# A change to a kernel

A Trainium2 kernel in Tile for eight cores. Each change is traced through the code before it is run; then its result is given, and at the end why.

## The reference

~~~python
import jax, jax.numpy as jnp
from jax import lax
import numpy as np
D_MODEL = 1024
BATCH = 1
SEQ = 1024
DEPTH = 1
CHUNK = 64
N_HEADS_SB = 8
HEAD_DIM_SB = 64
D_SB = N_HEADS_SB * HEAD_DIM_SB
N_GROUPS_SGU = 8
GROUP_DIM_SGU = 64
D_SGU = N_GROUPS_SGU * GROUP_DIM_SGU
SGU_CHUNK = 128
Q_BLOCK = 128
EPS = 1e-6
IN_WIDTHS = (D_SB, D_SB, D_SB, D_SB, D_SGU, D_SGU, D_SGU, D_MODEL, D_MODEL)
D_IN = 4 * D_SB + 3 * D_SGU + 2 * D_MODEL
kernel_name = 'stickbreak_sgu_gated_hybrid'
def rmsnorm(x, g):
    xf = x.astype(jnp.float32)
    y = xf * lax.rsqrt(jnp.mean(xf * xf, axis=-1, keepdims=True) + EPS)
    return (y * g.astype(jnp.float32)).astype(x.dtype)
def split_points():
    pts, acc = [], 0
    for w in IN_WIDTHS[:-1]:
        acc += w
        pts.append(acc)
    return pts
def stick_breaking_attention(q, k, v):
    b, s, h, dh = q.shape
    scale = dh ** -0.5
    qf = q.astype(jnp.float32).transpose(0, 2, 1, 3) * scale
    kf = k.astype(jnp.float32).transpose(0, 2, 1, 3)
    vf = v.astype(jnp.float32).transpose(0, 2, 1, 3)
    outs = []
    for start in range(0, s, Q_BLOCK):
        end = start + Q_BLOCK
        qb = qf[:, :, start:end]
        kb = kf[:, :, :end]
        vb = vf[:, :, :end]
        z = jnp.einsum('bhqd,bhkd->bhqk', qb, kb)
        t_idx = start + jnp.arange(Q_BLOCK)[:, None]
        s_idx = jnp.arange(end)[None, :]
        before = s_idx < t_idx
        log_keep = jnp.where(before, jax.nn.log_sigmoid(-z), 0.0)
        log_stick = lax.cumsum(log_keep, axis=3, reverse=True) - log_keep
        log_w = jax.nn.log_sigmoid(z) + log_stick
        w = jnp.where(before, jnp.exp(log_w), 0.0)
        outs.append(jnp.einsum('bhqk,bhkd->bhqd', w, vb))
    o = jnp.concatenate(outs, axis=2)
    return o.transpose(0, 2, 1, 3).astype(q.dtype)
def spatial_gating(u, v, ln_g, ln_b, w_s, b_s):
    b, s, g, c = v.shape
    vf = v.astype(jnp.float32)
    mu = jnp.mean(vf, axis=-1, keepdims=True)
    var = jnp.mean(jnp.square(vf - mu), axis=-1, keepdims=True)
    vn = (vf - mu) * lax.rsqrt(var + EPS) * ln_g.astype(jnp.float32) + ln_b.astype(jnp.float32)
    vn = vn.reshape(b, s // SGU_CHUNK, SGU_CHUNK, g, c)
    pos = jnp.arange(SGU_CHUNK)
    mask = (pos[None, :] // CHUNK) <= (pos[:, None] // CHUNK)
    w = jnp.where(mask[None], w_s.astype(jnp.float32), 0.0)
    mixed = jnp.einsum('gts,bnsgc->bntgc', w, vn) + b_s.astype(jnp.float32).T[None, None, :, :, None]
    return u * mixed.reshape(b, s, g, c).astype(u.dtype)
def setup_float32(seed: int = 0) -> dict:
    key = jax.random.key(0)
    ks = jax.random.split(key, 13)
    f32 = jnp.float32
    x = jax.random.normal(ks[0], (BATCH, SEQ, D_MODEL), f32)
    norm_g = 1.0 + 0.1 * jax.random.normal(ks[1], (DEPTH, D_MODEL), f32)
    w_in = jax.random.normal(ks[2], (DEPTH, D_MODEL, D_IN), f32) * D_MODEL ** -0.5
    sgu_ln_g = 1.0 + 0.1 * jax.random.normal(ks[3], (DEPTH, N_GROUPS_SGU, GROUP_DIM_SGU), f32)
    sgu_ln_b = 0.1 * jax.random.normal(ks[4], (DEPTH, N_GROUPS_SGU, GROUP_DIM_SGU), f32)
    w_spatial = jax.random.normal(ks[5], (DEPTH, N_GROUPS_SGU, SGU_CHUNK, SGU_CHUNK), f32) * SGU_CHUNK ** -0.5
    b_spatial = 1.0 + 0.1 * jax.random.normal(ks[6], (DEPTH, N_GROUPS_SGU, SGU_CHUNK), f32)
    w_up_a = jax.random.normal(ks[7], (DEPTH, D_SB, D_MODEL), f32) * D_SB ** -0.5
    w_up_b = jax.random.normal(ks[8], (DEPTH, D_SGU, D_MODEL), f32) * D_SGU ** -0.5
    w_out = jax.random.normal(ks[9], (DEPTH, D_MODEL, D_MODEL), f32) * D_MODEL ** -0.5
    final_norm_g = 1.0 + 0.1 * jax.random.normal(ks[10], (D_MODEL,), f32)
    return {'x': x, 'norm_g': norm_g, 'w_in': w_in, 'sgu_ln_g': sgu_ln_g, 'sgu_ln_b': sgu_ln_b,
            'w_spatial': w_spatial, 'b_spatial': b_spatial, 'w_up_a': w_up_a, 'w_up_b': w_up_b,
            'w_out': w_out, 'final_norm_g': final_norm_g}
def reference_float32(x, norm_g, w_in, sgu_ln_g, sgu_ln_b, w_spatial, b_spatial, w_up_a, w_up_b, w_out, final_norm_g):
    b, s, _ = x.shape
    pts = split_points()
    for l in range(DEPTH):
        h = rmsnorm(x, norm_g[l])
        proj = jnp.einsum('bsd,de->bse', h, w_in[l])
        q, k, v, z_a, u_b, v_b, z_b, g_a, g_b = jnp.split(proj, pts, axis=-1)
        y_a = stick_breaking_attention(
            q.reshape(b, s, N_HEADS_SB, HEAD_DIM_SB),
            k.reshape(b, s, N_HEADS_SB, HEAD_DIM_SB),
            v.reshape(b, s, N_HEADS_SB, HEAD_DIM_SB)).reshape(b, s, D_SB) * jax.nn.silu(z_a)
        y_b = spatial_gating(
            jax.nn.gelu(u_b).reshape(b, s, N_GROUPS_SGU, GROUP_DIM_SGU),
            jax.nn.gelu(v_b).reshape(b, s, N_GROUPS_SGU, GROUP_DIM_SGU),
            sgu_ln_g[l], sgu_ln_b[l], w_spatial[l], b_spatial[l]).reshape(b, s, D_SGU) * jax.nn.silu(z_b)
        p_a = jnp.einsum('bse,ed->bsd', y_a, w_up_a[l])
        p_b = jnp.einsum('bse,ed->bsd', y_b, w_up_b[l])
        merged = jax.nn.sigmoid(g_a) * p_a + jax.nn.sigmoid(g_b) * p_b
        x = x + jnp.einsum('bsd,de->bse', merged, w_out[l])
    return rmsnorm(x, final_norm_g)
_drawn_inputs = setup_float32
def setup_float32(seed=0):
    import zlib
    import numpy as np
    out = dict(_drawn_inputs(seed))
    spreads = {}
    factors = {'sgu_ln_g': 3.47, 'sgu_ln_b': 3.425, 'b_spatial': 2.735}
    for name, (base, spread) in spreads.items():
        noise = np.random.default_rng([zlib.crc32(name.encode()), seed]).standard_normal(out[name].shape)
        drawn = base * np.exp(spread * noise) if base else spread * noise
        out[name] = __import__('jax').numpy.asarray(drawn.astype(out[name].dtype))
    for name, factor in factors.items():
        out[name] = (out[name] * factor).astype(out[name].dtype)
    return out
def setup_inputs():
    return {k: jnp.asarray(v).astype(jnp.bfloat16) for k, v in setup_float32(0).items()}
def reference(**inputs):
    out = reference_float32(**{k: v.astype(jnp.float32) for k, v in inputs.items()})
    return jax.tree.map(lambda v: v.astype(jnp.bfloat16), out)
~~~

## The kernel

This version passes the check below.

~~~python
from contextlib import ExitStack
from concourse import mybir
import concourse.bass as bass
from concourse.libnrt import PhysicalAddress, get_dma_mask_from_physical
from concourse.replica_groups import logical_to_physical_core_id
BF = mybir.dt.bfloat16
F32 = mybir.dt.float32
ACT = mybir.ActivationFunctionType
ALU = mybir.AluOpType
ENG = mybir.EngineType
EPS = 1e-6
def input_shard_spec():
    return {}
def kernel(tc, ins, outs):
    nc = tc.nc
    x, w_in = ins["x"][0], ins["w_in"][0]
    out = outs[0][0]
    mult, add = ALU.mult, ALU.add
    pid = nc.partition_id()
    def after(inst, dep, why):
        tc.add_manual_dep(inst.ins, dep.ins.name, mybir.DependencyInfo(mybir.DependencyClass.Sync, mybir.DependencyReason.DATA), reason=why)
    with (
        tc.sbuf_pool(name="cst", bufs=1) as cst,
        tc.sbuf_pool(name="big", bufs=1) as big,
        tc.sbuf_pool(name="wk", bufs=2) as wk,
        tc.psum_pool(name="psA", bufs=3) as psA,
        ExitStack() as attention_psum,
        ExitStack() as tail_psum,
    ):
        psG = attention_psum.enter_context(tc.psum_pool(name="psG", bufs=1))
        hTo = big.tile([128, 8, 8, 16], BF, name="hTo")
        hT2 = big.tile([128, 2, 8, 512], BF, name="hT")
        hT = [hT2[:, c] for c in range(2)]
        xc_t = big.tile([128, 512], BF, name="xc_t")
        xc_s = big.tile([128, 4], F32, name="xc_s")
        xc_sr = big.tile([128, 8, 4], F32, name="xc_sr")
        yb = big.tile([128, 8, 64], BF, name="yb")
        yb_r = big.tile([128, 8, 64], BF, name="yb_r")
        ya = [big.tile([128, 4, 64], BF, name=f"ya{c}") for c in range(2)]
        ya_p = [big.tile([128, 8, 64], BF, name=f"ya_r{c}") for c in range(2)]
        ya_r = [t[0:64] for t in ya_p]
        fin = [big.tile([128, 256], BF, name=f"fin{i}") for i in range(4)]
        fin_all = hT2[:].rearrange("p c k t -> p (c k t)").rearrange("p (s d) -> p s d", s=8)
        with tc.collective(
            replica_groups=[list(range(8))],
            shared_outs=[hT2[:], xc_sr[:], yb_r[:], ya_r[0], ya_r[1]],
            sems=9,
        ) as cc, tc.manual_schedule(engines={ENG.PE, ENG.Activation, ENG.DVE, ENG.Pool, ENG.SP}):
            xt = big.tile([128, 4, 1024], BF, name="xt")
            xc = big.tile([128, 4, 128], BF, name="xc")
            wqk = big.tile([128, 8, 2, 64], BF, name="wqk")
            wn = big.tile([128, 8, 5, 64], BF, name="wn")
            def load_seg(eng, dst, seg):
                return eng.dma_start(out=dst, in_=w_in[:, bass.ds(pid * 64 + seg * 512, 64)].rearrange("(k p) c -> p k c", p=128))
            ngr = cst.tile([8, 128], BF, name="ngr")
            nc.scalar.dma_start(out=ngr[:], in_=ins["norm_g"][0].rearrange("(k p) -> k p", p=128))
            for b in range(4):
                (nc.scalar if b == 2 else nc.sync).dma_start(out=xt[:, b, :], in_=x[b * 128:(b + 1) * 128, :])
            for k in (0, 4):
                for a in range(2):
                    nc.sync.dma_start(out=wqk[:, k:k + 4, a, :], in_=w_in[k * 128:(k + 4) * 128, bass.ds(pid * 64 + a * 512, 64)].rearrange("(k p) c -> p k c", p=128))
            for s in range(5):
                if s == 0:
                    nc.sync.dma_start(out=xc[:], in_=x[512:1024, bass.ds(pid * 128, 128)].rearrange("(b p) c -> p b c", p=128))
                load_seg(nc.sync, wn[:, :, s, :], s + 2)
            wg = big.tile([128, 8, 2048], BF, name="wg")
            held = []
            wg_src = w_in[:, 3584:5632].rearrange("(k p) c -> p k c", p=128)
            warm = cst.tile([128, 1], F32, name="warm")
            wz = cst.tile([128, 512], BF, name="wz")
            nc.vector.memset(wz[:], 0.0)
            pz = psG.tile([128, 512], F32, name="pz", tag="g1")
            def keep_warm(n):
                for _ in range(n):
                    nc.tensor.matmul(pz[:], wz[:, 0:128], wz[:], start=True, stop=True)
            keep_warm(4)
            ident = cst.tile([128, 128], BF, name="ident")
            nc.gpsimd.memset(ident[:], 1.0)
            nc.gpsimd.affine_select(out=ident[:], in_=ident[:], compare_op=ALU.is_equal, fill=0.0, base=0, pattern=[[-1, 128]], channel_multiplier=1)
            epst = cst.tile([128, 1], F32, name="epst")
            nc.gpsimd.memset(epst[:], EPS)
            phalf = cst.tile([128, 8], F32, name="phalf")
            nc.gpsimd.memset(phalf[:], -0.5)
            m01 = cst.tile([128, 128], BF, name="m01")
            nc.gpsimd.memset(m01[:], 1.0)
            nc.gpsimd.affine_select(out=m01[:], in_=m01[:], compare_op=ALU.is_gt, fill=0.0, base=0, pattern=[[1, 128]], channel_multiplier=-1)
            negtri = cst.tile([128, 128], BF, name="negtri")
            nc.gpsimd.memset(negtri[:], -1.0)
            nc.gpsimd.affine_select(out=negtri[:], in_=negtri[:], compare_op=ALU.is_ge, fill=0.0, base=0, pattern=[[-1, 128]], channel_multiplier=1)
            for t in ya_p:
                nc.gpsimd.memset(t[64:128], 0.0)
            negones = cst.tile([128, 128], BF, name="negones")
            nc.gpsimd.memset(negones[:], -1.0)
            nc.scalar.activation(warm[:], epst[:], ACT.Sqrt)
            gT = cst.tile([128, 8], BF, name="gT")
            pg0 = psA.tile([128, 8], BF, name="pg0", tag="A")
            nc.tensor.transpose(pg0[:], ngr[:], ident[0:8, 0:8])
            nc.vector.tensor_copy(gT[:], pg0[:])
            gX = cst.tile([128, 8, 128], BF, name="gX")
            nc.vector.tensor_copy(gX[:, 0:4, :], gT[:, 0:4].unsqueeze(2).to_broadcast([128, 4, 128]))
            nc.scalar.activation(gX[:, 4:8, :], gT[:, 4:8].unsqueeze(2).to_broadcast([128, 4, 128]), ACT.Copy)
            gO = cst.tile([128, 1], F32, name="gO")
            nc.gpsimd.tensor_copy(gO[:], gT[:, bass.ds(pid, 1)])
            ss = cst.tile([128, 8], F32, name="ss")
            rs = cst.tile([128, 8], F32, name="rs")
            rhi = cst.tile([128, 8], BF, name="rhi")
            rsB = big.tile([128, 1024], F32, name="rsB")
            qT = big.tile([128, 1024], BF, name="qT")
            kT = big.tile([128, 1024], BF, name="kT")
            def square(b, eng):
                junk = wk.tile([128, 1024], BF, name="junk")
                if eng == "act":
                    nc.scalar.activation(junk[:], xt[:, b, :], ACT.Square, accum_out=ss[:, b:b + 1])
                else:
                    nc.vector.scalar_tensor_tensor(junk[:], xt[:, b, :], 1.0, xt[:, b, :], mult, mult, accum_out=ss[:, b:b + 1])
            def x_block(b):
                pt = psA.tile([128, 8, 128], BF, name="pt", tag="A")
                for k in range(8):
                    nc.tensor.transpose(pt[:, k, :], xt[:, b, k * 128:(k + 1) * 128], ident[:])
                nc.vector.tensor_tensor(hT[0][:, :, b * 128:(b + 1) * 128], pt[:], gX[:], mult)
            def row_scale(c):
                b4 = slice(c * 4, c * 4 + 4)
                nc.scalar.activation(rs[:, b4], ss[:, b4], ACT.Sqrt, scale=1.0 / 1024, bias=epst[:])
                nc.vector.reciprocal(rs[:, b4], rs[:, b4])
                nc.vector.tensor_copy(rhi[:, b4], rs[:, b4])
            def row_bcast(c):
                pr = psG.tile([128, 512], F32, name="pr", tag="g2")
                for b in range(4):
                    bb = c * 4 + b
                    nc.tensor.matmul(pr[:, b * 128:(b + 1) * 128], rhi[:, bb:bb + 1].to_broadcast([128, 128]), ident[:], start=True, stop=True)
                return pr
            def qk_mm(c, pq, ks, lo=0, hi=512):
                for k in ks:
                    nc.tensor.matmul(pq[:, lo:hi], wqk[:, k].rearrange("p a c -> p (a c)"), hT[c][:, k, lo:hi], start=(k == 0 and lo == 0), stop=(k == 7), skip_group_check=True)
            def qk_out(c, pq):
                cs = slice(c * 512, (c + 1) * 512)
                nc.vector.scalar_tensor_tensor(qT[0:64, cs], pq[0:64, :], 0.125, rsB[0:64, cs], mult, mult)
                for h in range(2):
                    def odd(t):
                        return t.rearrange("p (n two t) -> p n two t", two=2, t=128)[:, :, h, :]
                    nc.vector.tensor_tensor(odd(kT[h * 64:h * 64 + 64, cs]), odd(pq[64:128, :]), odd(rsB[64:128, cs]), mult)
                nc.vector.tensor_copy(qT[64:128, cs], qT[0:64, cs])
            def own_tile_mm():
                pt = psG.tile([128, 512], BF, name="pt", tag="g1")
                for b in range(4):
                    nc.tensor.transpose(pt[:, b * 128:(b + 1) * 128], xc[:, b, :], ident[:])
                nc.vector.tensor_scalar(xc_t[:], pt[:], gO[:], None, mult)
                cc.remote_dma_broadcast_einops(hT[1], xc_t[:], remote_sem=cc.sems[7], repeat="R p f -> S p R f")
                cc.wait_inc(cc.sems[7], 16, acquire=[hT[1]])
            def own_tile_sums():
                for b in range(4):
                    junk = wk.tile([128, 1024], BF, name="junk")
                    nc.scalar.activation(junk[:, 0:128], xc[:, b, :], ACT.Square, accum_out=xc_s[:, b:b + 1])
                cc.remote_dma_broadcast_einops(xc_sr[:], xc_s[:], remote_sem=cc.sems[8], repeat="R p f -> S p R f")
                cc.wait_inc(cc.sems[8], 16, acquire=[xc_sr[:]])
            lngb = cst.tile([128, 64], BF, name="lngb")
            lnbb = cst.tile([128, 64], BF, name="lnbb")
            wsp = cst.tile([128, 128], BF, name="wsp")
            bsp = cst.tile([128, 1], BF, name="bsp")
            held.append(nc.sync.dma_start(out=wsp[:], in_=ins["w_spatial"][0, bass.ds(pid, 1)].rearrange("o t s -> (o t) s")))
            nc.sync.dma_start(out=lngb[:], in_=ins["sgu_ln_g"][0, bass.ds(pid, 1), :].to_broadcast([128, 64]))
            nc.sync.dma_start(out=lnbb[:], in_=ins["sgu_ln_b"][0, bass.ds(pid, 1), :].to_broadcast([128, 64]))
            nc.sync.dma_start(out=bsp[:], in_=ins["b_spatial"][0, bass.ds(pid, 1)].rearrange("o t -> t o"))
            fg4 = cst.tile([128, 256], BF, name="fg4")
            xo = big.tile([128, 4, 256], BF, name="xo")
            x_own = x.rearrange("(g m p) (h d) -> h m p g d", g=4, m=2, h=4)[:, :, bass.ds(pid * 16, 16)]
            for q in range(4):
                for k in range(0, 8, 4):
                    nc.sync.dma_start(out=wg[:, k:k + 4, q * 512:(q + 1) * 512], in_=wg_src[:, k:k + 4, q * 512:(q + 1) * 512])
                    h, m = q, k // 4
                    if m == 0:
                        nc.sync.dma_start(out=fg4[h * 32:(h + 1) * 32, :], in_=ins["final_norm_g"].rearrange("(h d) -> h d", h=4)[h:h + 1, :].to_broadcast([32, 256]))
                    nc.sync.dma_start(out=xo[h * 32 + m * 16:h * 32 + (m + 1) * 16], in_=x_own[h, m])
            wub = big.tile([128, 4, 1024], BF, name="wub")
            wua = big.tile([128, 4, 1024], BF, name="wua")
            wo = big.tile([128, 8, 1024], BF, name="wo")
            for w, name in ((wub, "w_up_b"), (wua, "w_up_a")):
                for k in (0, 2):
                    nc.sync.dma_start(out=w[:, k:k + 2], in_=ins[name][0].rearrange("(k p) d -> p k d", p=128)[:, k:k + 2])
            wo_src = ins["w_out"][0].rearrange("(k p) d -> p k d", p=128)
            for k in range(2):
                nc.sync.dma_start(out=wo[:, k:k + 1], in_=wo_src[:, k:k + 1])
            tg = big.tile([128, 16, 128], BF, name="tg")
            def gates_mm(q):
                pg = (psG if q == 2 else psA).tile([128, 4, 128], F32, name="pg", tag="g2" if q == 2 else "A")
                for i in range(4):
                    m = q * 4 + i
                    for k in range(8):
                        nc.tensor.matmul(pg[:, i, :], wg[:, k, m * 128:(m + 1) * 128], hTo[:, k].rearrange("p m a -> p (m a)"), start=(k == 0), stop=(k == 7))
                return pg
            raw = big.tile([128, 8, 5, 64], BF, name="raw")
            def nat_mm(b, pn, lo, hi):
                for k in range(8):
                    nc.tensor.matmul(pn[:, lo:hi], hT[b // 4][:, k, b % 4 * 128:(b % 4 + 1) * 128], wn[:, k].rearrange("p a c -> p (a c)")[:, lo:hi], start=(k == 0), stop=(k == 7))
            def nat_out(b, pn):
                nc.vector.tensor_scalar(raw[:, b].rearrange("p a c -> p (a c)"), pn[:], rs[:, b:b + 1], None, mult)
            def nat_block(b):
                pn = (psG if b == 3 else psA).tile([128, 320], F32, name="pn", tag="g0" if b == 3 else "A")
                nat_mm(b, pn, 0, 320)
                nat_out(b, pn)
            groups = [
                [(1, 4, 0), (1, 5, 512), (1, 7, 896)],
                [(0, 0, 0), (0, 1, 512), (0, 3, 896)],
                [(1, 6, 0), (0, 2, 256)],
                [(1, 0, 0), (1, 1, 512)],
                [(1, 2, 0), (1, 3, 512)],
            ]
            gw = [1024, 1024, 512, 1024, 1024]
            gtag = ["g0", "g1", "g2", "g0", "g1"]
            where = {(c, j): (g, off) for g, gr in enumerate(groups) for c, j, off in gr}
            SP = [big.tile([128, gw[g]], BF, name=f"SP{g}") for g in range(5)]
            W = [big.tile([128, gw[g]], BF, name=f"W{g}") for g in range(5)]
            PS = {}
            def tstart(c, j):
                return max(j * 128, c * 512)
            def cols(t, c, j, b0, b1):
                g, off = where[(c, j)]
                o = off - tstart(c, j)
                return t[g][:, o + b0 * 128:o + b1 * 128]
            def phase1(g):
                ps = psG.tile([128, gw[g]], F32, name=f"ps{g}", tag=gtag[g])
                PS[g] = ps
                for c, j, off in groups[g]:
                    t0, t1 = tstart(c, j), (c + 1) * 512
                    half = slice(j % 2 * 64, j % 2 * 64 + 64)
                    nc.tensor.matmul(ps[:, off:off + t1 - t0], kT[half, j * 128:(j + 1) * 128], qT[half, t0:t1], start=(off % 512 == 0), stop=False, skip_group_check=True, tile_position=(j % 2 * 64, 0))
            def softplus(g):
                nc.scalar.activation(SP[g][:], PS[g][:], ACT.Softplus)
            def masks(g):
                for c, j, off in groups[g]:
                    if j * 128 >= c * 512:
                        sl = SP[g][:, off:off + 128]
                        nc.vector.tensor_mul(sl, sl, m01[:])
            R = {}
            def rsum(c, j):
                top, lo = c * 4 + 3, max(j + 2, c * 4)
                n = (top + 1 - lo) * 128
                r = big.tile([128, n], BF, name=f"R{c}_{j}")
                s1 = cols(SP, c, j + 1, lo, top + 1)
                if lo == j + 2:
                    nc.vector.tensor_add(r[:, :128], s1[:, :128], cols(SP, c, j + 2, lo, lo + 1))
                    if n > 128:
                        r1, _ = R[(c, j + 1)]
                        nc.vector.tensor_add(r[:, 128:n], s1[:, 128:n], r1[:, :n - 128])
                else:
                    r1, lo1 = R[(c, j + 1)]
                    assert lo1 == lo
                    nc.vector.tensor_add(r[:], s1, r1[:])
                R[(c, j)] = (r, lo)
            def phase2(g):
                ps = PS[g]
                for c, j, off in groups[g]:
                    top = c * 4 + 3
                    t0, t1 = tstart(c, j), (c + 1) * 512
                    n = t1 - t0
                    mm = []
                    if j < top:
                        lo = max(j + 1, c * 4)
                        if j + 1 >= c * 4:
                            mm.append((off + (j + 1) * 128 - t0, 128, negones[:], cols(SP, c, j + 1, j + 1, j + 2)))
                            lo = j + 2
                        if lo <= top:
                            r, rlo = R[(c, j)]
                            mm.append((off + lo * 128 - t0, (top + 1 - lo) * 128, negones[:], r[:, (lo - rlo) * 128:(top + 1 - rlo) * 128]))
                    mm.append((off, n, negtri[:], SP[g][:, off:off + n]))
                    for i, (o, m, l, r) in enumerate(mm):
                        nc.tensor.matmul(ps[:, o:o + m], l, r, start=False, stop=(i == len(mm) - 1), skip_group_check=True)
                nc.scalar.activation(W[g][:], ps[:], ACT.Exp)
                for c, j, off in groups[g]:
                    if j * 128 >= c * 512:
                        nc.gpsimd.affine_select(out=W[g][:, off:off + 128], in_=W[g][:, off:off + 128], compare_op=ALU.is_gt, fill=0.0, base=0, pattern=[[1, 128]], channel_multiplier=-1)
            sz = big.tile([128, 8, 2, 64], BF, name="sz")
            def av(c):
                po = (psG if c else psA).tile([128, 4, 64], F32, name="po", tag="g2" if c else "A")
                for b in range(4):
                    bb = c * 4 + b
                    for j in range(bb + 1):
                        nc.tensor.matmul(po[:, b, :], cols(W, c, j, bb, bb + 1), raw[:, j, 0, :], start=(j == 0), stop=(j == bb))
                nc.vector.tensor_tensor(ya[c][:], po[:], sz[:, c * 4:c * 4 + 4, 0, :], mult)
                cc.remote_dma_broadcast_einops(ya_r[c], ya[c][:], remote_sem=cc.sems[c], rearrange="R (S a) n c -> S (n a) R c", sizes={"a": 16})
                cc.wait_inc(cc.sems[c], 16, acquire=[ya_r[c]])
            for b in range(4):
                square(b, "act")
                x_block(b)
            keep_warm(1)
            row_scale(0)
            pq0 = psG.tile([128, 512], F32, name="pq0", tag="g0")
            for k in (0, 4):
                qk_mm(0, pq0, range(k, k + 4), 0, 384)
                qk_mm(0, pq0, range(k, k + 4), 384, 512)
            pns = [psA.tile([128, 320], F32, name=f"pn{b}", tag="A") for b in range(3)]
            own_tile_mm()
            for b in range(2):
                nat_mm(b, pns[b], 0, 64)
            pr0 = row_bcast(0)
            nc.scalar.activation(rsB[:, 0:512], pr0[:], ACT.Copy)
            own_tile_sums()
            mark = cst.tile([128, 1], F32, name="mark")
            after(held[0], nc.gpsimd.memset(mark[:], 0.0), "later loads behind the exchange of x")
            nat_mm(2, pns[2], 0, 64)
            qk_out(0, pq0)
            for lo in (64, 128, 192):
                for b in range(3):
                    nat_mm(b, pns[b], lo, lo + 64)
            phase1(1)
            for b in range(3):
                nat_mm(b, pns[b], 256, 320)
                if b < 2:
                    nat_out(b, pns[b])
            nc.vector.tensor_reduce(ss[:, 4:8], xc_sr[:].rearrange("p r b -> p b r"), axis=mybir.AxisListType.X, op=add)
            nc.scalar.activation(rs[:, 4:8], ss[:, 4:8], ACT.Sqrt, scale=1.0 / 1024, bias=epst[:])
            nat_out(2, pns[2])
            nc.vector.reciprocal(rs[:, 4:8], rs[:, 4:8])
            nc.vector.tensor_copy(rhi[:, 4:8], rs[:, 4:8])
            nat_block(3)
            pq1 = psA.tile([128, 512], F32, name="pq1", tag="A")
            qk_mm(1, pq1, range(2))
            pr1 = row_bcast(1)
            nc.scalar.activation(rsB[:, 512:1024], pr1[:], ACT.Copy)
            softplus(1)
            qk_mm(1, pq1, range(2, 8))
            qk_out(1, pq1)
            masks(1)
            own = bass.ds(pid * 16, 16)
            for c in range(2):
                nc.gpsimd.tensor_tensor(hTo[:, :, c * 4:c * 4 + 4, :], hT[c].rearrange("p k (m a) -> p k m a", a=128)[:, :, :, own], rsB[:].rearrange("p (m a) -> p m a", a=128)[:, c * 4:c * 4 + 4, own].unsqueeze(1).to_broadcast([128, 8, 4, 16]), mult)
            nat_block(4)
            nat_block(5)
            for g in (2, 0):
                phase1(g)
                softplus(g)
            pn = psA.tile([128, 320], F32, name="pn", tag="A")
            nat_mm(6, pn, 0, 320)
            masks(2)
            rsum(0, 1)
            rsum(0, 0)
            nat_out(6, pn)
            masks(0)
            rsum(1, 5)
            nat_block(7)
            rsum(1, 4)
            rsum(1, 3)
            quadm = cst.tile([128, 128], BF, name="quadm")
            nc.gpsimd.memset(quadm[:], 0.0)
            for base in range(-96, 97, 32):
                nc.gpsimd.affine_select(out=quadm[:], in_=quadm[:], compare_op=ALU.not_equal, fill=1.0, base=base, pattern=[[-1, 128]], channel_multiplier=1)
            nc.gpsimd.memset(wsp[0:64, 64:128], 0.0)
            bspf = cst.tile([128, 1], F32, name="bspf")
            nc.gpsimd.tensor_copy(bspf[:], bsp[:])
            gel = big.tile([128, 8, 2, 64], F32, name="gel")
            th = big.tile([128, 8, 2, 64], BF, name="th")
            st = big.tile([128, 8, 6], F32, name="st")
            nc.scalar.activation(gel[:, :, 1, :], raw[:, :, 3, :], ACT.Gelu_apprx_tanh)
            nc.scalar.activation(gel[:, :, 0, :], raw[:, :, 2, :], ACT.Gelu_apprx_tanh)
            nc.scalar.activation(th[:], raw[:, :, 1:5:3, :], ACT.Tanh, scale=0.5)
            for n in range(8):
                nc.vector.bn_stats(st[:, n, :], gel[:, n, 1, :])
            sm = {k: big.tile([128, 8], F32, name=f"sm_{k}") for k in ("mu", "df", "d2", "v", "v2", "v3", "rs", "nm")}
            nc.vector.tensor_add(sm["mu"][:], st[:, :, 1], st[:, :, 4])
            nc.vector.tensor_sub(sm["df"][:], st[:, :, 1], st[:, :, 4])
            nc.vector.tensor_add(sm["v"][:], st[:, :, 2], st[:, :, 5])
            nc.vector.tensor_mul(sm["d2"][:], sm["df"][:], sm["df"][:])
            nc.vector.tensor_scalar(sm["nm"][:], sm["mu"][:], 0.5, None, mult)
            nc.vector.scalar_tensor_tensor(sm["v2"][:], sm["d2"][:], 16.0, sm["v"][:], mult, add)
            nc.vector.tensor_scalar(sm["v3"][:], sm["v2"][:], 1.0 / 64, EPS, mult, add)
            nc.gpsimd.tensor_tensor(sm["rs"][:], sm["v3"][:], phalf[:], ALU.pow)
            phase2(1)
            phase2(2)
            phase2(0)
            vn = big.tile([128, 8, 64], F32, name="vn")
            vnb = big.tile([128, 8, 64], BF, name="vnb")
            sh = [128, 8, 64]
            graw = big.tile([128, 16, 128], F32, name="graw")
            def gates_raw(q):
                pg = gates_mm(q)
                nc.vector.tensor_copy(graw[:, q * 4:q * 4 + 4, :], pg[:])
            def gates_act(q):
                nc.scalar.activation(tg[:, q * 4:q * 4 + 4, :], graw[:, q * 4:q * 4 + 4, :], ACT.Tanh, scale=0.5)
            nc.vector.tensor_tensor(vn[:], gel[:, :, 1, :], sm["nm"][:].unsqueeze(2).to_broadcast(sh), ALU.subtract)
            def silu2(i):
                return nc.vector.scalar_tensor_tensor(sz[:, :, i, :], th[:, :, i, :], 1.0, raw[:, :, 1 + 3 * i, :], add, mult)
            silu2(0)
            gates_raw(0)
            wspT = cst.tile([128, 128], BF, name="wspT")
            pw = psA.tile([128, 128], BF, name="pw", tag="A")
            nc.tensor.transpose(pw[:], wsp[:], ident[:])
            nc.vector.tensor_copy(wspT[:], pw[:])
            nc.vector.tensor_tensor(vn[:], vn[:], sm["rs"][:].unsqueeze(2).to_broadcast(sh), mult)
            nc.vector.tensor_tensor(vn[:], vn[:], lngb[:].unsqueeze(1).to_broadcast(sh), mult)
            nc.vector.tensor_tensor(vnb[:], vn[:], lnbb[:].unsqueeze(1).to_broadcast(sh), add)
            gates_raw(1)
            for g in (4, 3):
                phase1(g)
                softplus(g)
            rsum(1, 2)
            rsum(1, 1)
            av(0)
            rsum(1, 0)
            pg2 = gates_mm(2)
            silu2(1)
            pm = psA.tile([128, 8, 64], F32, name="pm", tag="A")
            nc.tensor.matmul(pm[:], wspT[:], vnb[:], start=True, stop=True)
            ybt = big.tile([128, 8, 64], BF, name="ybt")
            nc.vector.scalar_tensor_tensor(ybt[:], pm[:], bspf[:], gel[:, :, 0, :], add, mult)
            yb_done = nc.vector.tensor_mul(yb[:], ybt[:], sz[:, :, 1, :])
            cc.remote_dma_broadcast_einops(yb_r[:], yb[:], remote_sem=cc.sems[2], rearrange="R (S a) n c -> S (n a) R c", sizes={"a": 16})
            cc.wait_inc(cc.sems[2], 16, acquire=[yb_r[:]])
            nc.vector.tensor_copy(graw[:, 8:12, :], pg2[:])
            for k0 in (2, 4, 6):
                d = nc.sync.dma_start(out=wo[:, k0:k0 + 2], in_=wo_src[:, k0:k0 + 2])
                after(d, yb_done, "late weights behind the exchanges")
            gates_act(0)
            gates_act(1)
            phase2(4)
            phase2(3)
            gates_act(2)
            pg3 = gates_mm(3)
            def y_t(src, n, name):
                pT = psA.tile([128, 4, n], F32, name="pT", tag="A")
                for k in range(4):
                    nc.tensor.matmul(pT[:, k, :], src[:].rearrange("p r c -> p (r c)")[:, k * 128:(k + 1) * 128], ident[:, 0:n], start=True, stop=True)
                yT = big.tile([128, 4, n], BF, name=name)
                if name != "ybT":
                    nc.scalar.activation(yT[:], pT[:], ACT.Copy)
                else:
                    nc.vector.tensor_copy(yT[:], pT[:])
                return yT
            yaT0 = y_t(ya_p[0], 64, "yaT0")
            ybT = y_t(yb_r, 128, "ybT")
            nc.scalar.activation(tg[:, 12:16, :], pg3[:], ACT.Tanh, scale=0.5)
            nc.scalar.activation(warm[:], epst[:], ACT.Sqrt)
            fgq = cst.tile([128, 256], BF, name="fgq")
            nc.gpsimd.tensor_scalar(fgq[:], fg4[:], 0.25, None, mult)
            mT = [big.tile([128, 4, 128], BF, name=f"mT{p}") for p in range(2)]
            def up(w, yT, p, ms=range(4), pu=None):
                pu = pu or psA.tile([128, 4, 64], F32, name="pu", tag="A")
                for m in ms:
                    for k in range(4):
                        nc.tensor.matmul(pu[:, m, :], w[:, k, (p * 4 + m) * 128:(p * 4 + m + 1) * 128], yT[:, k, :], start=(k == 0), stop=(k == 3))
                return pu
            def gate(pu, g0, c, p, lo=0, hi=64, m0=0, m1=4):
                mU = wk.tile([128, m1 - m0, hi - lo], BF, name=f"mU{g0}_{p}_{lo}_{m0}")
                nc.vector.scalar_tensor_tensor(mU[:], tg[:, g0 + p * 4 + m0:g0 + p * 4 + m1, c * 64 + lo:c * 64 + hi], 1.0, pu[:, m0:m1, lo:hi], add, mult)
                return mU
            def merge(p, c, u, v, lo=0, hi=64, m0=0, m1=4):
                nc.vector.tensor_add(mT[p][:, m0:m1, c * 64 + lo:c * 64 + hi], u, v)
            class Group:
                def __init__(self, i):
                    self.i = i
                    self.rows = slice(i * 32, i * 32 + 32)
                    self.d = big.tile([128, 256], F32, name=f"d{i}")
                    self.dg = big.tile([128, 256], BF if i == 2 else F32, name=f"dg{i}")
                    self.s2, self.rs = s2[:, i:i + 1], rn[:, i:i + 1]
                def start(self, whole=0):
                    self.parts = [(0, whole), (whole, 256)] if 0 < whole < 256 else [(0, 256)]
                    self.pus = []
                    self.whole = whole > 0
                    self.more()
                    self.pu = self.pus[0]
                def more(self):
                    lo, hi = self.parts[len(self.pus)]
                    pu = psT.tile([128, hi - lo], F32, name=f"pu{self.i}_{lo}", tag="T")
                    self.pus.append(pu)
                    if self.whole:
                        nc.scalar.activation(pu[:], xo[:, self.i, lo:hi], ACT.Copy, scale=4.0)
                def update(self, ks=range(8), part=slice(0, 2)):
                    for pu, (lo, hi) in list(zip(self.pus, self.parts))[part]:
                        for k in ks:
                            for h in range(4):
                                nc.tensor.matmul(pu[h * 32:(h + 1) * 32, :], mT[k // 4][:, k % 4, self.rows], wo[:, k, h * 256 + lo:h * 256 + hi], start=(k == 0 and not self.whole), stop=(k == 7), skip_group_check=self.whole, tile_position=(0, h * 32))
                def residual(self):
                    nc.vector.scalar_tensor_tensor(self.d[:], self.pu[:], 0.25, xo[:, self.i, :], mult, add)
                def square(self, eng=nc.scalar):
                    junk2 = wk.tile([128, 256], BF, name="junk2")
                    if eng is nc.scalar:
                        eng.activation(junk2[:], self.d[:], ACT.Square, accum_out=self.s2)
                    else:
                        eng.scalar_tensor_tensor(junk2[:], self.d[:], 1.0, self.d[:], mult, mult, accum_out=self.s2)
                def gain(self):
                    nc.gpsimd.tensor_mul(self.dg[:], self.d[:], fg4[:])
                def square_gain(self):
                    sq = [s2h[:, 2 * self.i - 4 + j:2 * self.i - 3 + j] for j in range(2)] if len(self.pus) > 1 else [self.s2]
                    for pu, s, (lo, hi) in zip(self.pus, sq, self.parts):
                        junk = wk.tile([128, hi - lo], BF, name=f"junk2{self.i}_{lo}")
                        nc.scalar.activation(junk[:], pu[:], ACT.Square, scale=0.25, accum_out=s)
                    for pu, (lo, hi) in zip(self.pus, self.parts):
                        nc.vector.tensor_mul(self.dg[:, lo:hi], pu[:], fgq[:, lo:hi])
                def scale(self):
                    f = fin[self.i]
                    if self.i < 2:
                        nc.scalar.activation(f[:], self.dg[:], ACT.Copy, scale=self.rs)
                    elif self.i == 2:
                        nc.vector.tensor_scalar(f[:], self.dg[:], self.rs, None, mult)
                    else:
                        nc.vector.tensor_scalar(f[:, 0:160], self.dg[:, 0:160], self.rs, None, mult)
                        nc.scalar.activation(f[:, 160:256], self.dg[:, 160:256], ACT.Copy, scale=self.rs)
            s2 = cst.tile([128, 4], BF, name="s2")
            minus = cst.tile([128, 1], F32, name="minus")
            nc.gpsimd.memset(minus[:], -1.0)
            s2h = cst.tile([128, 4], BF, name="s2h")
            rn = cst.tile([128, 4], F32, name="rn")
            def half_sum(i, j, pss=None):
                pss = pss or psS.tile([128, 2], F32, name="pss", tag="S")
                for h in range(4):
                    hs = slice(h * 32, (h + 1) * 32)
                    nc.tensor.matmul(pss[hs, 0:1], quadm[:, hs], s2h[:, 2 * i - 4 + j:2 * i - 3 + j], start=(j == 0), stop=(j == 1), skip_group_check=True, tile_position=(0, h * 32))
                return pss
            def root(lo, hi, pss=None):
                if pss is None:
                    pss = psS.tile([128, 2], F32, name="pss", tag="S")
                    nc.tensor.matmul(pss[:, 0:hi - lo], quadm[:], s2[:, lo:hi], start=True, stop=True)
                nc.scalar.activation(rn[:, lo:hi], pss[:, 0:hi - lo], ACT.Sqrt, scale=1.0 / 1024, bias=epst[:])
            def invert(lo, hi, eng=nc.vector):
                if eng is nc.vector:
                    eng.reciprocal(rn[:, lo:hi], rn[:, lo:hi])
                else:
                    eng.tensor_tensor(rn[:, lo:hi], rn[:, lo:hi], minus[:], ALU.pow)
            low = tail_psum.enter_context(nc.allow_low_precision(reason="sums of squares of quarter rows, rounded like the rows themselves"))
            A, B, C, D = (Group(i) for i in range(4))
            av(1)
            attention_psum.close()
            psT = tail_psum.enter_context(tc.psum_pool(name="psT", bufs=4))
            psS = tail_psum.enter_context(tc.psum_pool(name="psS", bufs=1))
            for p in range(2):
                uA = gate(up(wua, yaT0, p), 0, 0, p)
                uB = gate(up(wub, ybT[:, :, 0:64], p), 8, 0, p)
                merge(p, 0, uA[:], uB[:])
            lo4, hi4 = range(0, 4), range(4, 8)
            A.start(256)
            A.update(lo4)
            B.start()
            C.start(128)
            C.more()
            B.update(lo4)
            A.update(hi4)
            A.square_gain()
            B.update(hi4)
            yaT1 = y_t(ya_p[1], 64, "yaT1")
            B.residual()
            root(0, 1)
            invert(0, 1)
            pB0 = up(wub, ybT[:, :, 64:128], 0)
            uB0 = gate(pB0, 8, 1, 0)
            B.gain()
            B.square()
            A.scale()
            D.start(160)
            pA0 = psA.tile([128, 4, 64], F32, name="pu", tag="A")
            pB1 = up(wub, ybT[:, :, 64:128], 1, range(1))
            up(wua, yaT1, 0, pu=pA0)
            uA0 = gate(pA0, 0, 1, 0, 0, 32)
            merge(0, 1, uA0[:], uB0[:, :, 0:32], 0, 32)
            up(wub, ybT[:, :, 64:128], 1, range(1, 2), pB1)
            root(1, 2)
            up(wub, ybT[:, :, 64:128], 1, range(2, 4), pB1)
            invert(1, 2, nc.gpsimd)
            D.more()
            B.scale()
            uB1 = gate(pB1, 8, 1, 1)
            pA1 = [psA.tile([128, 4, 64], F32, name="pu", tag="A") for _ in range(2)]
            for i in range(2):
                up(wua, yaT1, 1, range(2 * i, 2 * i + 2), pA1[i])
            def part(i, lo):
                return gate(pA1[i], 0, 1, 1, lo, lo + 32, 2 * i, 2 * i + 2)
            def put(i, lo, u):
                merge(1, 1, u[:], uB1[:, 2 * i:2 * i + 2, lo:lo + 32], lo, lo + 32, 2 * i, 2 * i + 2)
            us = [part(i, 0) for i in range(2)]
            for i in range(2):
                put(i, 0, us[i])
            uA0 = gate(pA0, 0, 1, 0, 32, 64)
            us = [part(0, 32)]
            merge(0, 1, uA0[:], uB0[:, :, 32:64], 32, 64)
            us.append(part(1, 32))
            for i in range(2):
                put(i, 32, us[i])
            first, last = slice(0, 1), slice(1, 2)
            C.update(lo4)
            C.update(hi4)
            C.square_gain()
            D.update(range(0, 3), first)
            rC = half_sum(2, 0)
            D.update(range(3, 6), first)
            root(2, 3, half_sum(2, 1, rC))
            D.update(range(6, 8), first)
            D.update(range(8), last)
            invert(2, 3)
            C.scale()
            D.square_gain()
            root(3, 4, half_sum(3, 1, half_sum(3, 0)))
            invert(3, 4)
            D.scale()
            for arm in tc.SwitchCoreId([ENG.Pool, ENG.SP], n=128):
                rank = arm.logical % 8
                first = arm.logical - rank
                phys = [logical_to_physical_core_id(first + r, arm.node_id_4) for r in range(8)]
                masks_in = [get_dma_mask_from_physical(p, phys[0]) for p in phys]
                to = PhysicalAddress.from_phys(phys[0], node_id=arm.node_id_4)
                for i in range(4):
                    parts = [(fin_all[i * 32:(i + 1) * 32, rank, h * 256:(h + 1) * 256], fin[i][h * 32:(h + 1) * 32, :]) for h in range(4)]
                    if rank == 0:
                        for o, f in parts:
                            nc.gpsimd.tensor_copy(o, f)
                    else:
                        pieces = [([bass.Src(f)], [bass.Dst(o, rid=to.rid, pnc=to.pnc, write_sem=cc.sems[3 + i].sem)]) for o, f in parts]
                        cc.remote_dma_fused([bass.RemoteDMATransfer(dma_engine_mask=masks_in[rank], pieces=pieces)])
                if rank == 0:
                    orow = out.rearrange("(m s a) d -> m a s d", m=8, s=8)
                    for i in range(4):
                        cc.wait_inc(cc.sems[3 + i], sum(m.bit_count() for m in masks_in[1:]), acquire=[fin_all[i * 32:(i + 1) * 32, 1:8]])
                        for m in (2 * i, 2 * i + 1):
                            nc.sync.dma_start(out=orow[m], in_=fin_all[m * 16:(m + 1) * 16])
~~~

## The check

Each version is built for the chip and then run in the instruction-level simulator with its race detector on. The run must end, and the outputs must be finite and agree with the reference within bounds. A version can fail by a data race, a semaphore race, a deadlock, NaN or inf, wrong values, a read of memory that it has not written, or a refusal by the build. The simulator fills memory that was never written with NaN and refuses most reads of bytes that still belong to an earlier tile. Tile gives a tile its slot at its first write; tiles of one tag take their slots in the order in which the code first writes them, while other ready work may be reordered; a deadlock over slots is found when the kernel is built.

## Change 1, to the kernel above

~~~diff
--- before.py
+++ after.py
@@ -432,11 +432,11 @@
             fgq = cst.tile([128, 256], BF, name="fgq")
             nc.gpsimd.tensor_scalar(fgq[:], fg4[:], 0.25, None, mult)
             mT = [big.tile([128, 4, 128], BF, name=f"mT{p}") for p in range(2)]
-            def up(w, yT, p, ms=range(4), pu=None):
+            def up(w, yT, p, ms=range(4), pu=None, m0=0):
                 pu = pu or psA.tile([128, 4, 64], F32, name="pu", tag="A")
                 for m in ms:
                     for k in range(4):
-                        nc.tensor.matmul(pu[:, m, :], w[:, k, (p * 4 + m) * 128:(p * 4 + m + 1) * 128], yT[:, k, :], start=(k == 0), stop=(k == 3))
+                        nc.tensor.matmul(pu[:, m - m0, :], w[:, k, (p * 4 + m) * 128:(p * 4 + m + 1) * 128], yT[:, k, :], start=(k == 0), stop=(k == 3))
                 return pu
             def gate(pu, g0, c, p, lo=0, hi=64, m0=0, m1=4):
                 mU = wk.tile([128, m1 - m0, hi - lo], BF, name=f"mU{g0}_{p}_{lo}_{m0}")
@@ -459,7 +459,8 @@
                     self.pu = self.pus[0]
                 def more(self):
                     lo, hi = self.parts[len(self.pus)]
-                    pu = psT.tile([128, hi - lo], F32, name=f"pu{self.i}_{lo}", tag="T")
+                    pool, tag = (psA, "A") if self.i == 3 else (psT, "T")
+                    pu = pool.tile([128, hi - lo], F32, name=f"pu{self.i}_{lo}", tag=tag)
                     self.pus.append(pu)
                     if self.whole:
                         nc.scalar.activation(pu[:], xo[:, self.i, lo:hi], ACT.Copy, scale=4.0)
@@ -495,8 +496,6 @@
                         nc.vector.tensor_scalar(f[:, 0:160], self.dg[:, 0:160], self.rs, None, mult)
                         nc.scalar.activation(f[:, 160:256], self.dg[:, 160:256], ACT.Copy, scale=self.rs)
             s2 = cst.tile([128, 4], BF, name="s2")
-            minus = cst.tile([128, 1], F32, name="minus")
-            nc.gpsimd.memset(minus[:], -1.0)
             s2h = cst.tile([128, 4], BF, name="s2h")
             rn = cst.tile([128, 4], F32, name="rn")
             def half_sum(i, j, pss=None):
@@ -510,11 +509,8 @@
                     pss = psS.tile([128, 2], F32, name="pss", tag="S")
                     nc.tensor.matmul(pss[:, 0:hi - lo], quadm[:], s2[:, lo:hi], start=True, stop=True)
                 nc.scalar.activation(rn[:, lo:hi], pss[:, 0:hi - lo], ACT.Sqrt, scale=1.0 / 1024, bias=epst[:])
-            def invert(lo, hi, eng=nc.vector):
-                if eng is nc.vector:
-                    eng.reciprocal(rn[:, lo:hi], rn[:, lo:hi])
-                else:
-                    eng.tensor_tensor(rn[:, lo:hi], rn[:, lo:hi], minus[:], ALU.pow)
+            def invert(lo, hi):
+                nc.vector.reciprocal(rn[:, lo:hi], rn[:, lo:hi])
             low = tail_psum.enter_context(nc.allow_low_precision(reason="sums of squares of quarter rows, rounded like the rows themselves"))
             A, B, C, D = (Group(i) for i in range(4))
             av(1)
@@ -544,33 +540,33 @@
             B.gain()
             B.square()
             A.scale()
-            D.start(160)
-            pA0 = psA.tile([128, 4, 64], F32, name="pu", tag="A")
             pB1 = up(wub, ybT[:, :, 64:128], 1, range(1))
-            up(wua, yaT1, 0, pu=pA0)
-            uA0 = gate(pA0, 0, 1, 0, 0, 32)
-            merge(0, 1, uA0[:], uB0[:, :, 0:32], 0, 32)
+            pA0 = up(wua, yaT1, 0)
+            uA0 = [gate(pA0, 0, 1, 0, lo, lo + 32) for lo in (0, 32)]
+            merge(0, 1, uA0[0][:], uB0[:, :, 0:32], 0, 32)
             up(wub, ybT[:, :, 64:128], 1, range(1, 2), pB1)
             root(1, 2)
             up(wub, ybT[:, :, 64:128], 1, range(2, 4), pB1)
-            invert(1, 2, nc.gpsimd)
+            pA1 = [psT.tile([128, 2, 64], F32, name=f"pA1{i}", tag="T") for i in range(2)]
+            for i in range(2):
+                up(wua, yaT1, 1, range(2 * i, 2 * i + 2), pA1[i], 2 * i)
+            D.start(160)
             D.more()
+            uB1 = [gate(pB1, 8, 1, 1, 0, 32)]
+            invert(1, 2)
             B.scale()
-            uB1 = gate(pB1, 8, 1, 1)
-            pA1 = [psA.tile([128, 4, 64], F32, name="pu", tag="A") for _ in range(2)]
-            for i in range(2):
-                up(wua, yaT1, 1, range(2 * i, 2 * i + 2), pA1[i])
             def part(i, lo):
-                return gate(pA1[i], 0, 1, 1, lo, lo + 32, 2 * i, 2 * i + 2)
+                mU = wk.tile([128, 2, 32], BF, name=f"mV{i}_{lo}")
+                nc.vector.scalar_tensor_tensor(mU[:], tg[:, 4 + 2 * i:6 + 2 * i, 64 + lo:96 + lo], 1.0, pA1[i][:, :, lo:lo + 32], add, mult)
+                return mU
             def put(i, lo, u):
-                merge(1, 1, u[:], uB1[:, 2 * i:2 * i + 2, lo:lo + 32], lo, lo + 32, 2 * i, 2 * i + 2)
+                merge(1, 1, u[:], uB1[lo // 32][:, 2 * i:2 * i + 2, :], lo, lo + 32, 2 * i, 2 * i + 2)
             us = [part(i, 0) for i in range(2)]
             for i in range(2):
                 put(i, 0, us[i])
-            uA0 = gate(pA0, 0, 1, 0, 32, 64)
-            us = [part(0, 32)]
-            merge(0, 1, uA0[:], uB0[:, :, 32:64], 32, 64)
-            us.append(part(1, 32))
+            merge(0, 1, uA0[1][:], uB0[:, :, 32:64], 32, 64)
+            uB1.append(gate(pB1, 8, 1, 1, 32, 64))
+            us = [part(i, 32) for i in range(2)]
             for i in range(2):
                 put(i, 32, us[i])
             first, last = slice(0, 1), slice(1, 2)
~~~

### Trace

1. The diff, hunk by hunk:
 - `up` gains `m0=0`; the PSUM index becomes `m - m0`.
 - `more` takes group D's (i == 3) tiles from `psA` tag "A" instead of `psT` tag "T".
 - The `minus` tile and its memset go.
 - `invert` loses the Pool `pow` branch and always uses `nc.vector.reciprocal`.
 - Tail: `D.start(160)`/`D.more()` move below the `up` calls. `pA0` comes from `up` itself and is gated in two halves at once. `pA1[i]` becomes `[128, 2, 64]` in `psT`. `uB1` becomes a list of two halves. `part` gets its own tags `mV{i}_{lo}`.

2. Indices of `up` with `m0`. For i=0, `range(0, 2)` and m0=0 write `pu[:, 0]` and `pu[:, 1]`. For i=1, `range(2, 4)` and m0=2 write `pu[:, 0]` and `pu[:, 1]`, from weight columns `(4+2)*128` and `(4+3)*128`. Both fit `[128, 2, 64]`. Other callers keep m0=0.

3. `part` against the old gate. The old call with g0=0, p=1, c=1, m0=2i gave `tg[:, 4+2i:6+2i, 64+lo:96+lo]`, which is the new expression. It reads `pA1[i][:, :, lo:lo + 32]`, shape [128, 2, 32], matching `mU`. `put` uses `uB1[lo // 32][:, 2i:2i+2, :]`: lo=0 takes element 0, and lo=32 takes element 1, appended before the second `put` loop. Shapes and values agree.

4. `minus` and `invert`. The only call that passed an engine, `invert(1, 2, nc.gpsimd)`, is now `invert(1, 2)`. No printed line still names `minus`. On DVE the reciprocal follows `uB1[0]`, which needs PE to finish `pB1`; PE reaches that without waiting for the reciprocal. `root(1, 2)` precedes the D copies on ACT, and `B.scale()` follows them. There is no circle here.

5. Slots of tag "T" (four). First writes in code order: A's tile, C's two, then B's through `B.update(lo4)`. `pA1[0]` and `pA1[1]` then need two released slots. A's is read last in `A.square_gain()`, and B's in `B.residual()`, both earlier in code. C's tiles stay live. This does not lock.

6. Slots of tag "A" (three). The tail order is the pT of yaT1, `pB0`, `pB1`, `pA0`, D0 [128, 160], D1 [128, 96]. pT is read by the ACT copy, and `pB0` by `uB0`. When D0 is first written, `pB1` and `pA0` may still be live, so D0 can take `pB0`'s slot. D1 then needs `pA0`'s slot, freed by both halves of `uA0` on DVE, which precede it in code. `pB1` stays live until `uB1[1]`, and nothing later asks for the tag. No deadlock results. Every tile pads to one bank, so 3 + 4 + 1 = 8 banks is unchanged.

7. SBUF. The four `mV` tags and `mU8_1_32_0` replace three old gate tags, and `minus` goes: under 1 KiB of growth.

8. Group D's seed. `D.start(160)` gives `self.whole = True` and parts (0,160) and (160,256). `more` executes `nc.scalar.activation(pu[:], xo[:, self.i, lo:hi], ACT.Copy, scale=4.0)`, an ACT write that puts 4x into PSUM. `update` then issues matmuls with `start=(k == 0 and not self.whole)`, False for every k. Does k=0 add to the seed? The Trainium skill's page on PSUM states that ACT writes neither set nor clear the written-bits; a matmul without the first flag adds where the bit is set and overwrites where it is clear, and a first-flagged matmul clears the whole 2 KiB bank over the quadrants written. So the bank's previous TensorE writes decide.

9. The version before the change, for contrast. D0 and D1 reused A's and B's banks in `psT`. B's k=0 matmuls carry start over 256 columns in each quadrant and set bits 0..255. A's columns 0..255 were set by its own update matmuls, which never start. Columns 0..159 and 0..95 were therefore set, and the seed survived.

10. The bits in `psA` now, with D0 in `pB0`'s bank. `up(wub, ybT[:, :, 64:128], 0)` runs m = 0, 1, 2, 3, each with `start=(k == 0)` on 64 columns:
 - m=0 clears the bank and sets 0..63.
 - m=1 clears it again and sets 64..127.
 - m=2 leaves only 128..191 set.
 - m=3 leaves only 192..255 set.
 All 128 output partitions are written, so this holds in all four quadrants. D0's columns 0..159 have clear bits. The copy leaves them clear.

11. First trip of `D.update(range(0, 3), first)`: k=0, h=0..3, each `pu[h*32:(h+1)*32, 0:160]`, start False, bits clear. The product overwrites 4x and sets the bits. At k=1 it adds, and so on to k=7. The seed is gone; only the `w_out` product remains.

12. D1 in `pA0`'s bank: `up(wua, yaT1, 0)` has the same four starts and leaves bits set on 192..255 only. D1 covers columns 0..95, all clear, so its seed is overwritten too. Does another slot choice rescue either? The 64-wide `y_t` tile starts on every k and also ends with 192..255 set. `pB1` is an `up` tile, where even after its first m only 0..63 could be set, and it stays live anyway. No choice covers 0..159.

13. Does anything restore x for group D? `residual()` is called only for B. `D.square_gain()` squares `pu` at scale 0.25 and multiplies `pu` by `fgq`, assuming 4x is already inside. Rows 96..127 of each core's 128 therefore come out as the normalised branch without x.

14. Moved banks and the race question: `pA1` in `psT` uses start on each m, so old bits there do no harm. Tile orders the reuse of slots, and the old readers precede in code. All data read is finite.

15. Weighing: slots, shapes and engine orders close. The seeded accumulation of group D fails on every schedule, silently, and drops the residual from a quarter of the output rows. The forecast is finite but wrong values.

Verdict before the run: it gives wrong values (chance of passing: 4 in 100).

### Result

The version gave wrong values.

~~~text
AssertionError: relative error 4.234778e-01 > 2e-2
assert 0.4234778135426108 < 0.02
~~~

## Trying a fix

Steps 10 to 12 found it: both `psA` banks leave columns 0..159 and 0..95 clear, so `D.update` overwrites the 4x seed. The relative error 4.234778e-01 against 2e-2 fits one quarter of rows losing x. A repair must set those bits before the ACT copy.

~~~diff
--- before.py
+++ after.py
@@ -464,4 +464,6 @@
                     self.pus.append(pu)
                     if self.whole:
+                        if self.i == 3:
+                            nc.tensor.matmul(pu[:], wz[:, 0:128], wz[:, 0:hi - lo], start=True, stop=True)
                         nc.scalar.activation(pu[:], xo[:, self.i, lo:hi], ACT.Copy, scale=4.0)
                 def update(self, ks=range(8), part=slice(0, 2)):
~~~

The zero matmul sets the bits of every column of D0 and D1 in all four quadrants; ACT then replaces the data, and the updates add. The new risk is that PE waits for the slot of D1, but both `uA0` gates need only `pA0`, issued earlier on PE, so no circle forms. The bank count stays 8 and `wz` is still live. A and C keep their slots from the passing version. A hidden second fault seems unlikely. Chance of passing: 89 in 100.

The patched version passed the check.

The run confirms that with the zero matmul the patched version passes the simulator's check; it was not run on a chip. The fault is cured and the change kept, for one extra PE matmul per D tile, which the ACT copy awaits. "A repair must set those bits before the ACT copy" is too strong: adding x afterwards, as `residual()` does for B, would also serve. The seeds of A and C still rest on inherited bits.

## Why change 1 failed

The deciding rule is on the Trainium skill's PSUM page: ACT writes leave the written-bits alone, and a matmul without the first flag adds only where a bit is set. Before the change D's tiles shared tag "T" with A and B, likely inheriting bits over all their columns; no line set those bits for D, so its seed depended on which tiles had used the banks before. A chip would be harmed too, silently: trn2 is measured to follow this rule.

The trace in hindsight. The forecast was right. Steps 8 to 12 decided it, and they hold. Step 6's slot assignment, D0 on `pB0`'s bank and D1 on `pA0`'s, is one possible placement that no message names; step 12 removes the dependence on it. Step 9's placement on the banks of A and B is likewise inferred. The failing run reached a comparison of values, which answers the slot and engine-order doubts of steps 4 to 7 and the race doubt of step 14 for this check. The patched version passes with the slots where the change put them, so setting D's bits was enough for the check.

To carry over. When a PSUM tile seeded by ScalarE or VectorE and accumulated without a first flag moves to another pool or tag, or the tiles that use its bank before it change, work out which columns the bank's previous matmuls left set, counting each later start in that bank as a clear of the whole bank over its quadrants.
